# A change to a kernel

A Trainium2 kernel in raw Bass. Each change is traced through the code before it is run; then its result is given, and at the end why.

## The inputs

From the reference program:

~~~python
D_MODEL = 1024
BATCH = 1
SEQ = 512
DEPTH = 2
CHUNK = 64
N_META = 16
EPS = 1e-6
NEG_INF = -1e30
FFN_RESIDUAL = 0.5
D_FF = 2816
D_CONV = 512
CONV_WIDTH = 3
D_SSM = 512
SSM_GROUP = 16
SSM_GROUPS = D_SSM // SSM_GROUP
SSM_STATE = 64
DT_MIN = 0.001
DT_MAX = 0.1
D_IN_EVEN = 3 * D_CONV + D_SSM
D_MIX_EVEN = D_CONV + D_SSM
N_HEADS = 16
N_KV_HEADS = 4
Q_PER_KV = N_HEADS // N_KV_HEADS
HEAD_DIM = 64
D_QKV = (N_HEADS + 2 * N_KV_HEADS) * HEAD_DIM
WINDOW = 128
WINDOW_CHUNKS = WINDOW // CHUNK
N_EVEN = (DEPTH + 1) // 2
N_ODD = DEPTH // 2
kernel_name = 'hybrid_conv_s5_swa_macaron_trunk'
~~~

The reference program's inputs, by name, type and shape:

~~~text
x: float32 [1, 512, 1024]
meta_tokens: float32 [16, 1024]
norm_ff1: float32 [2, 1024]
ff1_w_gate: float32 [2, 1024, 2816]
ff1_w_up: float32 [2, 1024, 2816]
ff1_w_down: float32 [2, 2816, 1024]
norm_mix: float32 [2, 1024]
even_w_in: float32 [1, 1024, 2048]
conv_w: float32 [1, 3, 512]
ssm_lambda_re: float32 [1, 32, 64]
ssm_lambda_im: float32 [1, 32, 64]
ssm_log_step: float32 [1, 32]
ssm_b_re: float32 [1, 32, 64, 16]
ssm_b_im: float32 [1, 32, 64, 16]
ssm_c_re: float32 [1, 32, 16, 64]
ssm_c_im: float32 [1, 32, 16, 64]
ssm_d: float32 [1, 512]
glu_w: float32 [1, 512, 512]
glu_b: float32 [1, 512]
even_w_out: float32 [1, 1024, 1024]
attn_w_qkv: float32 [1, 1024, 1536]
attn_q_norm: float32 [1, 64]
attn_k_norm: float32 [1, 64]
attn_sinks: float32 [1, 16]
attn_w_o: float32 [1, 1024, 1024]
norm_ff2: float32 [2, 1024]
ff2_w_gate: float32 [2, 1024, 2816]
ff2_w_up: float32 [2, 1024, 2816]
ff2_w_down: float32 [2, 2816, 1024]
~~~

## The kernel

This version passes the check below. Parts that the changes do not touch are left out, as marked.

~~~python
import math
from contextlib import ExitStack
import concourse.bass as bass
from concourse import mybir
F32 = mybir.dt.float32
F32R = mybir.dt.float32r
I32 = mybir.dt.int32
ALU = mybir.AluOpType
ACT = mybir.ActivationFunctionType
AX_X = mybir.AxisListType.X
P = 128
ARENA = 11300
BLK = 16
UNITW = BLK * P
def trunk_program(nc, a, out, stop=None):
    SEQ, DM = a["x"].shape[1], a["x"].shape[2]
    META = a["meta_tokens"].shape[0]
    L = META + SEQ
    KD = DM // P
    DFF = a["ff1_w_gate"].shape[2]
    NF = DFF // P
    PART = [12, NF - 12]
    DC = a["conv_w"].shape[2]
    KC = DC // P
    G, ST = a["ssm_lambda_re"].shape[1:]
    H = a["ssm_b_re"].shape[3]
    T = P // H
    NCH = L // T
    GT = P // H
    NT = SEQ // P
    NH = a["attn_sinks"].shape[1]
    HD = a["attn_q_norm"].shape[1]
    NKV = (a["attn_w_qkv"].shape[2] // HD - NH) // 2
    QP = NH // NKV
    CH = 64
    BAND = P + CH
    KEYS = BAND + META
    NB = NT * NKV
    KB = KEYS - P
    EPS = 1e-6
    QSTEPS = 14
    assert ST * 2 == P and T * H == P and NCH * T == L and NH * HD == DM and META % 16 == 0
# ... lines 43 to 57 left out
    ALL = (0, L // 2, 2)
    REAL = (META, SEQ, 1)
    V_CONV = 6 * KD
    V_GLUB = V_CONV + 3 * KC
    V_QN, V_KN, NV = V_GLUB + KC, V_GLUB + KC + 1, V_GLUB + KC + 2
    with ExitStack() as ctx:
        def sb(name, shape, dt=F32):
            return ctx.enter_context(nc.sbuf_tensor(name, shape, dt))
        def sem(name):
            return ctx.enter_context(nc.semaphore(name))
        h = sb("h", [P, KD, L])
        xh = sb("xh", [P, KD, L], F32R)
        xl = sb("xl", [P, KD, L], F32R)
        act_h = sb("act_h", [P, PART[0], L], F32R)
        act_l = sb("act_l", [P, PART[0], L], F32R)
        raw = sb("raw", [P, 2, UNITW])
        wh = sb("wh", [P, 2, UNITW], F32R)
        wl = sb("wl", [P, 2, UNITW], F32R)
        t_a = sb("t_a", [P, L])
        t_b = sb("t_b", [P, L])
        t_c = sb("t_c", [P, L])
        sq = sb("sq", [P, L])
        ssq = sb("ssq", [P, L])
        r = sb("r", [P, L])
        ident = sb("ident", [P, P])
        ones = sb("ones", [P, P])
        pair_ones = sb("pair_ones", [P, P])
# ... lines 85 to 90 stand in the diff
        def carve(sizes):
            at, got = 0, []
            for n in sizes:
                got.append(arena[:, at:at + n])
                at += n
            assert at <= ARENA, at
            return got
        (v_xs, v_meta, v_vec, v_lam, v_c4, v_c2, b4, b2, small_all, pw_all) = carve(
            [NT * DM, 2 * G * H, P, 2 * P, 4 * P, 4 * P, G * H, G * H, 24 * G, 5 * (T + 1) * G])
        c4, c2 = v_meta[:, 0:G * H], v_meta[:, G * H:2 * G * H]
        bb4, bb2 = v_c4, v_c2
        v_xs = v_xs.rearrange("p (t d) -> p t d", t=NT)
        v_lam = v_lam.rearrange("p (c n) -> p c n", c=2)
        v_c4 = v_c4.rearrange("p (t n) -> p t n", t=4)
        v_c2 = v_c2.rearrange("p (t n) -> p t n", t=4)
        assert DM <= 2 * G * H
        small = small_all.rearrange("p (n g) -> p n g", g=G)
        pw = pw_all.rearrange("p (n k g) -> p n k g", n=5, g=G)
# ... lines 109 to 111 left out
        assert 3 * WCL <= NT * DM
# ... lines 113 to 115 left out
        (tab, u_t, hc, uc, u_c, blt, kloc, z, zs, y_t) = carve(
            [WTAB, L, L + 2, WP, WC, WP, WP, WC, WC, L])
# ... lines 118 to 135 left out
        va = va.rearrange("p (j n) -> p j n", j=NT)
        vb = vb.rearrange("p (j n) -> p j n", j=NT)
        s_all = s_all.rearrange("p (b n) -> p b n", b=2)
        stat = stat.rearrange("p (b k n) -> p b k n", b=2, k=8)
        rq = rq.rearrange("p (b n) -> p b n", b=2)
        nq = nq.rearrange("p (b n) -> p b n", b=2)
# ... lines 142 to 148 stand in the diff
        gated = [sem(f"gated{n}") for n in range(4)]
        act_h_done = [sem(f"act_h_done{n}") for n in range(4)]
        act_ready = [sem(f"act_ready{n}") for n in range(4)]
        sq_done, ssq_step, xh_done, x_ready = sem("sq_done"), sem("ssq_step"), sem("xh_done"), sem("x_ready")
        ssum_full, var_ready, sd_ready, r_ready = sem("ssum_full"), sem("var_ready"), sem("sd_ready"), sem("r_ready")
        prep = sem("prep")
        piece_out = [sem("piece_out0"), sem("piece_out1")]
        tab_landed, kloc_landed = sem("tab_landed"), [sem("kloc_zero"), sem("kloc_landed")]
        dve_mix = sem("dve_mix")
        xf, xe, yf, ye = sem("xbank_full"), sem("xbank_evac"), sem("ybank_full"), sem("ybank_evac")
        yah_done, ya_ready = sem("yah_done"), sem("ya_ready")
        z_step = sem("z_step")
        z_ready, yth_done, yt_ready = sem("z_ready"), sem("yth_done"), sem("yt_ready")
        krow_ready = sem("krow_ready")
        yb_prod, ybh_done, yb_ready = sem("yb_prod"), sem("ybh_done"), sem("yb_ready")
        hn_sq, hn_sum, hn_var, hn_sd, hn_ready = sem("hn_sq"), sem("hn_sum"), sem("hn_var"), sem("hn_sd"), sem("hn_ready")
        hn_step, qn_step, k_step = sem("hn_step"), sem("qn_step"), sem("k_step")
        rtok_full, rtok_ready, v_ready = sem("rtok_full"), sem("rtok_ready"), sem("v_ready")
        vmeta_full = sem("vmeta_full")
        k_cur_ready, bias_ready = sem("k_cur_ready"), sem("bias_ready")
        pn_ready = sem("pn_ready")
        s_full, s_evac, at_step, nm_ready, p_ready, es_ready = sem("s_full"), sem("s_evac"), sem("at_step"), sem("nm_ready"), sem("p_ready"), sem("es_ready")
        pt_full, pt_evac, o_full = sem("pt_full"), sem("pt_evac"), sem("o_full")
        oh_done, ol_done = sem("oh_done"), sem("ol_done")
        fin_full, fin_evac, out_done = sem("fin_full"), sem("fin_evac"), sem("out_done")
# ... lines 174 to 177 left out
        def wait(eng, s, v):
            if not isinstance(v, int) or v > 0:
                eng.wait_ge(s, v)
        def value_windows(t):
            first, second = slice(0, CH), slice(CH, P)
            at = [(va[CH:P, t, :], first), (vb[0:CH, t, :], second)]
            return at + ([(va[0:CH, t + 1, :], second)] if t + 1 < NT else [])
        def span(col):
            c0, nh, nb = col
            return slice(c0, c0 + nb * nh)
        def halves(ap, col):
            return ap[:, span(col)].rearrange("p (b n) -> p b n", b=col[2]) if col[2] > 1 else ap[:, span(col)]
# ... lines 190 to 192 left out
        def _(pool):
# ... lines 194 to 199 left out
            const(g.memset(ident[:], 0.0))
            const(g.affine_select(out=ident[:], in_=ident[:], compare_op=ALU.not_equal, fill=1.0, base=0,
                                  pattern=[[-1, P]], channel_multiplier=1))
            const(g.memset(ones[:], 1.0))
            const(g.memset(pair_ones[:], 0.0))
            const(g.memset(pair_ones[0:HD, 0:HD], 1.0))
            const(g.memset(pair_ones[HD:P, HD:P], 1.0))
            const(g.memset(sg[0:ST, :], 1.0))
            const(g.memset(sg[ST:P, :], -1.0))
            assert made[0] == 8
            n_par = 0
            for half in range(2):
                rows = slice(half * ST, (half + 1) * ST)
                re, im = a["ssm_b_re"][0].rearrange("g p h -> p g h"), a["ssm_b_im"][0].rearrange("g p h -> p g h")
                for dst, src in ((b4, (re, im)[half]), (b2, (im, re)[half])):
                    pool.dma_start(dst[rows, :].rearrange("p (g h) -> p g h", g=G), src).then_inc(par_landed, 16)
                    n_par += 1
                cols = slice(half * ST, (half + 1) * ST)
                cre, cim = (a[n][0].rearrange("(t a) h p -> (a h) t p", t=4) for n in ("ssm_c_re", "ssm_c_im"))
                for dst, src in ((v_c4, (cre, cim)[half]), (v_c2, (cim, cre)[half])):
                    pool.dma_start(dst[:, :, cols], src).then_inc(par_landed, 16)
                    n_par += 1
            pool.dma_start(small[:, 0, :], a["ssm_log_step"].partition_broadcast(P)).then_inc(par_landed, 16)
            pool.dma_start(d16[:].rearrange("p g h -> p (g h)"), a["ssm_d"].partition_broadcast(H)).then_inc(par_landed, 16)
            assert n_par + 2 == 10
            steps = [0]
            def did(ins):
                ins.then_inc(prep, 1)
                steps[0] += 1
                pool.wait_ge(prep, steps[0])
            def tt(o, x, y, op):
                did(g.tensor_tensor(o, x, y, op))
# ... lines 232 to 238 stand in the diff
            RND = 1.5 * 2.0 ** 23
            def exp_of(o, x):
                ts(S(T0), x, -180.0, ALU.max, 180.0, ALU.min)
                ts(S(KF), S(T0), 1.0 / math.log(2.0), ALU.mult)
                ts(S(KF), S(KF), RND, ALU.add)
                ts(S(KF), S(KF), -RND, ALU.add)
# ... lines 245 to 339 left out
            v3 = lambda t: t.rearrange("p (g h) -> p g h", g=G)
            bc = lambda x: x.unsqueeze(2).to_broadcast([P, G, H])
            did(g.tensor_scalar(S(T2), S(CW), sg[:, 0:1], None, ALU.mult))
            tmp5 = v3(ptmp[:, 0:G * H])
# ... lines 344 to 431 left out
            pool.dma_start(sink_t, a["attn_sinks"].partition_broadcast(P)).then_inc(sink_landed, 16)
# ... lines 433 to 446 left out
        def _(sp):
            def load_unit(c, i, sources):
                wait(sp, wl_ready, c - 1 + 2 * i)
                for src, b0, nk in sources:
                    m = src.shape[2]
                    sp.dma_start(raw[:, c % 2, b0 * P:b0 * P + nk * m].rearrange("p (k m) -> p k m", k=nk), src).then_inc(raw_landed[c % 2], 16)
            def by_rows(w):
                return w.rearrange("(k p) f -> p k f", p=P)
            def ffn_loads(n):
# ... lines 456 to 459 left out
                for nf in PART:
                    def gate_up(i):
                        for s in range(2):
                            cols = bass.ds((2 * i + s + f0) * P, P)
                            load_unit(u0 + s, i, [(wg[:, :, cols], 0, KD), (wu[:, :, cols], KD, KD)])
                    def down(i):
                        for s in range(2):
                            cols = bass.ds((2 * i + s) * P, P)
                            load_unit(u0 + nf + s, i, [(wd[:, f0:f0 + nf // 2, cols], 0, nf // 2), (wd[:, f0 + nf // 2:f0 + nf, cols], nf // 2, nf // 2)])
                    gate_up(0)
                    with sp.Fori(1, nf // 2) as i:
                        gate_up(i)
                    with sp.Fori(0, KD // 2) as i:
# ... lines 473 to 490 stand in the diff
                for s, (c0, c1) in enumerate(((3 * DC, 2 * DC), (0, DC))):
                    load_unit(MIX[0] + s, i, [(w_in[:, :, c0 + i * P:c0 + (i + 1) * P], 0, KD), (w_in[:, :, c1 + i * P:c1 + (i + 1) * P], KD, KD)])
            glu = by_rows(a["glu_w"][0])
            load_unit(GLU[0], 0, [(glu[:, 0:KC // 2, :], 0, KC // 2), (glu[:, KC // 2:KC, :], KC // 2 * KC, KC // 2)])
            def two_column_tiles(w, u0, s, i):
                load_unit(u0 + s, i, [(w[:, :, bass.ds((2 * (2 * i + s) + n) * P, P)], n * KD, KD) for n in range(2)])
            w_out = by_rows(a["even_w_out"][0])
            with sp.Fori(0, KD // 4) as i:
# ... lines 499 to 503 left out
            load_unit(ATT[0], 0, [(w_qkv[:, :, NH * HD + n * P:NH * HD + (n + 1) * P], n * KD, KD) for n in range(2)])
            v0 = (NH + NKV) * HD
            load_unit(ATT[0] + 1, 0, [(w_qkv[:, 0:KD // 2, v0:v0 + NKV * HD], 0, KD // 2), (w_qkv[:, KD // 2:KD, v0:v0 + NKV * HD], KD, KD // 2)])
            with sp.Fori(0, NKV // 2) as i:
# ... lines 508 to 510 left out
            with sp.Fori(0, KD // 4) as i:
# ... lines 512 to 514 left out
            for d in range(KD):
                sp.wait_ge(fin_evac, d + 1)
                sp.dma_start(out[0, :, d * P:(d + 1) * P].rearrange("(t p) f -> p t f", p=P),
                             arena[:, d * 512:(d + 1) * 512].rearrange("p (t f) -> p t f", t=NT)).then_inc(out_done, 16)
            sp.wait_ge(out_done, 16 * KD)
        @block.tensor
        def _(pe):
            def mm3(pair, slot, blocks, x_h, x_l, k0, col, before_last=None, n_last=1):
# ... lines 523 to 525 left out
                    if k == n - n_last and before_last:
                        before_last()
                    for q, (w, x) in enumerate(((wh, x_h), (wh, x_l), (wl, x_h))):
                        for hf in range(nb):
                            last = nc.tensor.matmul(ps[:, 2 * pair + hf, 0:nh], w[:, slot, b * P:(b + 1) * P],
                                                    x[:, k0 + k, c0 + hf * nh:c0 + (hf + 1) * nh],
                                                    start=(k == 0 and q == 0), stop=(k == n - 1 and q == 2))
# ... lines 533 to 539 stand in the diff
            def x_job(u, j, pair, slot, blocks, col, m=None, new_unit=True):
                if new_unit:
                    pe.wait_ge(wl_ready, u + 1)
                wait(pe, tile_evac, j - 1)
                before = None
                if m is not None:
                    pe.wait_ge(x_ready, KD * m + KD - 1)
                    before = lambda: pe.wait_ge(x_ready, KD * m + KD)
                mm3(pair, slot, blocks, xh, xl, 0, col, before).then_inc(tile_full, 1)
            def ffn(n, col):
                m = FFNORM[n]
                u0, j0 = FF[n]
                done = 0
                for part, nf in enumerate(PART):
                    def gate_up(i, m=None):
# ... lines 555 to 561 stand in the diff
                    with pe.Fori(1, nf // 2) as i:
                        gate_up(i)
                    u0 += nf
                    j0 += 2 * nf
                    done += nf
                    with pe.Fori(0, KD // 2) as i:
                        for s in range(2):
# ... lines 569 to 571 left out
                            mm3(s, (u0 + s) % 2, range(nf), act_h, act_l, 0, col,
                                lambda: pe.wait_ge(act_ready[n], done)).then_inc(tile_full, 1)
                    u0 += KD
                    j0 += KD
            X = ps[:, 4:6, :].rearrange("p b n -> p (b n)")
            Y = ps[:, 6:8, :].rearrange("p b n -> p (b n)")
            pe.wait_ge(consts, 8)
            pe.wait_ge(vec_landed, 13 * 16)
            nc.tensor.transpose(X[:, 0:NV], v_vec[0:NV, :], ident[0:NV, 0:NV])
# ... lines 581 to 594 stand in the diff
                    last = nc.tensor.transpose(ps[:, b, t * P:(t + 1) * P], v[:, t, :], ident[:])
            last.then_inc(init_full, 1)
            ffn(0, ALL)
            def ssm_out(i):
                pe.wait_ge(z_ready, 2 * i + 2)
                pe.wait_ge(kloc_landed[1], 16 * T * (i + 1))
# ... lines 601 to 607 left out
            def y_features(i):
# ... lines 609 to 611 left out
                for t in range(T):
                    last = nc.tensor.transpose(ps[:, 6 + t // 4, (t % 4) * NCH:(t % 4 + 1) * NCH],
                                               yv[:, t, :], ident[0:NCH, 0:NCH])
                last.then_inc(yf, 1)
            def mixer(i, m=None):
                u, j = MIX[0] + 2 * i, MIX[1] + 4 * i
                s0 = MIX[0] % 2
                x_job(u, j, 0, s0, range(KD), ALL, m)
                if m is not None:
                    token_sums(m, ALL)
                else:
                    ssm_out(i - 1)
                x_job(u, j + 1, 1, s0, range(KD, 2 * KD), ALL, new_unit=False)
                if m is None:
                    y_features(i - 1)
                pe.wait_ge(tile_evac, j + 1)
                wait(pe, xe, 4 * i)
                if m is not None:
                    pe.wait_ge(var_ready, m + 1)
                uv = u_t.rearrange("p (c t) -> p c t", t=T)
                for t in range(T):
                    last = nc.tensor.transpose(X[0:NCH, t * P:(t + 1) * P], uv[:, :, t], ident[:])
                last.then_inc(xf, 1)
                x_job(u + 1, j + 2, 0, 1 - s0, range(KD), ALL)
                pe.wait_ge(xe, 4 * i + 1)
                wait(pe, ye, 4 * i)
                for g in range(GT):
                    last = nc.tensor.transpose(ps[:, 6 + g // 4, (g % 4) * NCH:(g % 4 + 1) * NCH],
                                               uc4[0:NCH, g, :], ident[0:NCH, 0:NCH])
                last.then_inc(yf, 1)
                pe.wait_ge(tab_landed, 16 * (i + 1))
                for g in range(GT):
                    last = nc.tensor.transpose(X[:, g * P:(g + 1) * P], bl[:, g, :], ident[:])
                last.then_inc(xf, 1)
                x_job(u + 1, j + 3, 1, 1 - s0, range(KD, 2 * KD), ALL, new_unit=False)
# ... lines 647 to 655 left out
                for g in range(GT):
                    o = ps[:, 6 + g // 4, (g % 4) * NCH:(g % 4 + 1) * NCH]
                    nc.tensor.matmul(o[0:ST], blt_g[:, g, ST:P], u_g[:, g, :], start=True, stop=True)
                    last = nc.tensor.matmul(o[ST:P], blt_g[:, g, 0:ST], u_g[:, g, :], start=True, stop=True)
# ... lines 660 to 666 left out
            for k in range(KC):
# ... lines 668 to 670 left out
                mm3(k % 2, GLU[0] % 2, range(k, KC * KC, KC), act_h, act_l, 2 * KC, ALL).then_inc(tile_full, 1)
            def project(u0, j0, col, inputs):
                with pe.Fori(0, KD // 4) as i:
                    for s in range(2):
                        for n in range(2):
# ... lines 676 to 680 left out
                            mm3(n, (u0 + s) % 2, range(n * KD, (n + 1) * KD), act_h, act_l, 0, col,
                                lambda: pe.wait_ge(*inputs[1]), inputs[2]).then_inc(tile_full, 1)
            project(*WOUT, ALL, ([(ya_ready, KC), (yb_ready, KC - 1)], (yb_ready, KC), 1))
            ffn(1, ALL)
            ffn(2, ALL)
            u0, j0 = ATT
            def key_sums(t):
                pe.wait_ge(hn_sq, t + 1)
                for hf in range(2):
                    last = nc.tensor.matmul(ps[:, 4 + 2 * t + hf, 0:ALL[1]], pair_ones[:], (t_b, sq)[t][:, hf * ALL[1]:(hf + 1) * ALL[1]], start=True, stop=True)
                last.then_inc(hn_sum, 1)
            x_job(u0, j0, 0, u0 % 2, range(KD), ALL, 4)
            token_sums(4, ALL)
            x_job(u0, j0 + 1, 1, u0 % 2, range(KD, 2 * KD), ALL, new_unit=False)
            pe.wait_ge(var_ready, 5)
# ... lines 696 to 698 left out
            VW = NKV * HD
            def v_tile(bank, c0):
                for k in range(KD):
                    for q, (x, w) in enumerate(((xh, wh), (xl, wh), (xh, wl))):
                        last = nc.tensor.matmul(ps[:, bank, 0:VW], x[:, k, c0:c0 + P], w[:, slot, k * VW:(k + 1) * VW],
# ... lines 704 to 706 left out
            v_tile(0, META)
            key_sums(1)
            v_tile(1, META + P).then_inc(tile_full, 1)
            pe.wait_ge(hn_var, 1)
            pe.wait_ge(r_ready, 5)
            for t in range(NT):
                nc.tensor.matmul(ps[:, 5, t:t + 1], r[0:1, META + t * P:META + (t + 1) * P], ones[0:1, 0:1], start=True, stop=True)
            nc.tensor.matmul(ps[0:META, 5, NT:NT + 1], r[0:1, 0:META], ones[0:1, 0:1], start=True, stop=True).then_inc(rtok_full, 1)
            v_tile(4, 0).then_inc(vmeta_full, 1)
            pe.wait_ge(tile_evac, j0 + 2)
            v_tile(2, META + 2 * P)
            v_tile(3, META + 3 * P).then_inc(tile_full, 1)
            def query_part(g, t, half):
                slot = (u0 + g) % 2
                if half == 0:
# ... lines 722 to 727 left out
                for k in range(half * KD // 2, (half + 1) * KD // 2):
# ... lines 729 to 732 left out
                if half:
                    last.then_inc(tile_full, 1)
            def query_sums(g, t):
                pe.wait_ge(hn_sq, 2 + 2 * g + t + 1)
                pe.wait_ge(tile_evac, j0 + 4 + 2 * g + t + 1)
                for b in range(NT):
                    last = nc.tensor.matmul(ps[:, 2 * t, 2 * b:2 * b + 2], (t_b, sq)[t][:, b * P:(b + 1) * P], pair_ones[:, 0:P:HD], start=True, stop=True)
                last.then_inc(hn_sum, 1)
            def scores(n):
# ... lines 742 to 747 left out
                for k in range(QP):
                    rows = slice((k % 2) * HD, (k % 2 + 1) * HD)
# ... lines 750 to 752 left out
            def probs_t(n):
# ... lines 754 to 756 left out
                for k in range(QP):
                    p = s_all[:, n % 2, k * KEYS:(k + 1) * KEYS]
                    at = ((k % 2) * 2 + k // 2) * P
                    nc.tensor.transpose(ps[:, 6, at:at + P], p[:, 0:P], ident[:])
                    last = nc.tensor.transpose(ps[0:KB, 7, at:at + P], p[:, P:KEYS], ident[:])
                last.then_inc(pt_full, 1)
            def values(n):
# ... lines 764 to 767 left out
                cols = slice(g * HD, (g + 1) * HD)
                for hh in range(2):
                    o = ps[hh * HD:(hh + 1) * HD, 1 + 2 * (j % 2), 0:2 * P]
                    nc.tensor.matmul(o, va[:, j, cols], p_a[:, hh * 2 * P:(hh + 1) * 2 * P], start=True, stop=False)
                    last = nc.tensor.matmul(o, vb[0:KB, j, cols], p_b[0:KB, hh * 2 * P:(hh + 1) * 2 * P], start=False, stop=True)
                last.then_inc(o_full, 1)
            pe.wait_ge(tile_evac, j0 + 4)
            for t in range(2):
                for half in range(2):
                    query_part(0, t, half)
# ... lines 778 to 798 left out
            for d in range(KD):
                pe.wait_ge(tile_evac, FF[3][1] + FJ - KD + d + 1)
                wait(pe, fin_evac, d - 3)
                for t in range(NT):
                    last = nc.tensor.transpose(ps[:, 4 + d % 4, t * P:(t + 1) * P], h[:, d, META + t * P:META + (t + 1) * P], ident[:])
                last.then_inc(fin_full, 1)
        @block.scalar
        def _(act):
            def split_high(c, i, jobs):
                act.wait_ge(raw_landed[c % 2], 32 * (c // 2 + 1) + 32 * i)
                wait(act, tile_full, jobs)
                nc.scalar.activation(wh[:, c % 2, :], raw[:, c % 2, :], ACT.Copy).then_inc(wh_ready, 1)
            def norm_input(m, d, col, evacuated):
# ... lines 812 to 817 stand in the diff
                cols = span(col)
                act.wait_ge(var_ready, m + 1)
                nc.scalar.activation(sq[:, cols], sq[:, cols], ACT.Sqrt).then_inc(sd_ready, 1)
            def ffn(n, col):
                m = FFNORM[n]
                u0, j0 = FF[n]
                cols = span(col)
                done = 0
                for part, nf in enumerate(PART):
                    def gate_up(i, first=False):
# ... lines 828 to 834 stand in the diff
                            act.wait_ge(gated[n], k + 1)
                            nc.scalar.activation(act_h[:, s + 2 * i, cols], t_c[:, cols], ACT.Copy).then_inc(act_h_done[n], 1)
                    gate_up(0, part == 0)
                    with act.Fori(1, nf // 2) as i:
                        gate_up(i)
                    u0 += nf
                    j0 += 2 * nf
                    done += nf
                    def down(i, last=False):
                        for s in range(2):
                            if not (last and s == 1):
                                split_high(u0 + s + 1, i, j0 + s + 2 * i)
                            if part == 1 and n < 3:
                                norm_input(m + 1, s + 2 * i, col, (tile_evac, j0 + s + 2 * i + 1))
                    if part == 1 and n == 3:
                        with act.Fori(0, KD // 2 - 1) as i:
                            down(i)
                        down(KD // 2 - 1, True)
                    else:
                        with act.Fori(0, KD // 2) as i:
# ... lines 855 to 862 stand in the diff
            def gelu(i):
                act.wait_ge(xf, 4 * i + 4)
                nc.scalar.activation(yc[0:NCH].rearrange("c (t g h) -> c g t h", t=T, g=GT),
                                     X[0:NCH, :].rearrange("c (g t h) -> c g t h", t=T, g=GT), ACT.Gelu_apprx_tanh).then_inc(xe, 1)
            def y_high(i):
                act.wait_ge(ye, 4 * i + 4)
                nc.scalar.activation(act_h[:, 2 * KC + i, :], y_t, ACT.Copy).then_inc(yth_done, 1)
            def mixer(i, first):
                u, j = MIX[0] + 2 * i, MIX[1] + 4 * i
                split_high(MIX[0] + 1, i, j)
                if first:
                    root_mean(1, ALL)
# ... lines 875 to 879 left out
                if not first:
# ... lines 881 to 892 left out
            for k in range(KC):
                act.wait_ge(tile_full, GLU[1] + k + 1)
                nc.scalar.activation(halves(t_b, ALL), banks(2 * (k % 2), ALL), ACT.Sigmoid,
                                     bias=vec[:, V_GLUB + k:V_GLUB + k + 1]).then_inc(tile_evac, 1)
                act.wait_ge(yb_prod, k + 1)
                nc.scalar.activation(act_h[:, KC + k, :], t_a[:], ACT.Copy).then_inc(ybh_done, 1)
            def project(u0, j0, col, m):
                with act.Fori(0, KD // 4) as i:
                    for s in range(2):
                        split_high(u0 + s + 1, i, j0 + 2 * s + 4 * i)
                        for n in range(2):
                            norm_input(m, 2 * s + n + 4 * i, col, (tile_evac, j0 + 2 * s + n + 4 * i + 1))
            project(*WOUT, ALL, 2)
            ffn(1, ALL)
            ffn(2, ALL)
            u0, j0 = ATT
            split_high(u0 + 1, 0, j0)
            root_mean(4, ALL)
            for t in range(2):
                act.wait_ge(tile_evac, j0 + t + 1)
                if t == 1:
                    act.wait_ge(r_ready, 5)
                nc.scalar.activation((t_b, sq)[t][:], (t_a, t_c)[t][:], ACT.Square).then_inc(hn_sq, 1)
            split_high(u0 + 2, 0, j0 + 2)
            for t in range(2):
                act.wait_ge(hn_var, t + 1)
                nc.scalar.activation(s_all[:, t, 0:L], (t_b, sq)[t][:], ACT.Sqrt).then_inc(hn_sd, 1)
            act.wait_ge(rtok_ready, 2)
            act.wait_ge(tile_full, j0 + 4)
            for t in range(2, NT):
                for out_v, rows in value_windows(t):
                    last = nc.scalar.activation(out_v, ps[rows, t, 0:NKV * HD], ACT.Copy, scale=rtok[rows, t:t + 1])
            last.then_inc(tile_evac, 1)
            split_high(u0 + 3, 0, j0 + 4)
            def query_tile(g, t):
# ... lines 928 to 930 left out
                nc.scalar.activation((t_b, sq)[t][:, 0:SEQ], ps[:, 2 * t, :], ACT.Square).then_inc(hn_sq, 1)
                nc.scalar.activation(q_hat[:, g % 2, t, :], ps[:, 2 * t, :], ACT.Copy, scale=vec[:, V_QN:V_QN + 1]).then_inc(tile_evac, 1)
            def exps(n):
                st = stat[:, n % 2]
                act.wait_ge(nm_ready, n + 1)
                for k in range(QP):
                    p = s_all[:, n % 2, k * KEYS:(k + 1) * KEYS]
                    nc.scalar.activation(p, p, ACT.Exp, bias=st[:, 2, k:k + 1], accum_out=st[:, 4, k:k + 1])
# ... lines 939 to 944 left out
            def out_high(n):
                g, j = divmod(n, NT)
                act.wait_ge(o_full, n + 1)
                nc.scalar.activation(act_h[:, 2 * g:2 * g + 2, META + j * P:META + (j + 1) * P],
# ... lines 949 to 973 left out
        def _(dve):
            v = nc.vector
            def split_low(c, i):
                dve.wait_ge(wh_ready, c + 2 * i + 1)
                v.tensor_tensor(wl[:, c % 2, :], raw[:, c % 2, :], wh[:, c % 2, :].bitcast(F32), ALU.subtract).then_inc(wl_ready, 1)
            def tile(pair, col):
                return banks(2 * pair, col)
            def clear_sums(m):
# ... lines 982 to 990 stand in the diff
            def rms(m, col):
                cols = span(col)
                dve.wait_ge(ssum_full, m + 1)
                v.tensor_scalar(halves(sq, col), banks(4, col), 1.0 / DM, EPS, ALU.mult, ALU.add).then_inc(var_ready, 1)
                dve.wait_ge(sd_ready, m + 1)
                v.reciprocal(r[:, cols], sq[:, cols]).then_inc(r_ready, 1)
                dve.wait_ge(r_ready, m + 1)
            def residual(d, j, pair, scale, m, col):
# ... lines 999 to 1001 left out
                if m is not None:
                    norm_input(m, d, col)
            def ffn(n, col):
                m = FFNORM[n]
                u0, j0 = FF[n]
                cols = span(col)
                done = 0
                for part, nf in enumerate(PART):
                    def gate_up(i, first=False):
# ... lines 1011 to 1017 stand in the diff
                            dve.wait_ge(tile_full, j + 2)
                            wait(dve, act_ready[n], k)
                            v.tensor_tensor(halves(t_c, col), tile(1, col), halves(r, col), ALU.mult).then_inc(tile_evac, 1)
                            dve.wait_ge(tile_evac, j + 2)
                            dve.wait_ge(silu_done[n], k + 1)
                            v.tensor_tensor(t_c[:, cols], t_c[:, cols], t_b[:, cols], ALU.mult).then_inc(gated[n], 1)
                            dve.wait_ge(act_h_done[n], k + 1)
                            v.tensor_tensor(act_l[:, s + 2 * i, cols], t_c[:, cols], act_h[:, s + 2 * i, cols].bitcast(F32), ALU.subtract).then_inc(act_ready[n], 1)
# ... lines 1026 to 1032 left out
                    if more is not None:
                        clear_sums(more)
# ... lines 1035 to 1045 left out
                            down(i)
                    u0 += KD
                    j0 += KD
            X = ps[:, 4:6, :].rearrange("p b n -> p (b n)")
            dve.wait_ge(init_full, 1)
            v.tensor_copy(vec[:], X[:, 0:NV])
            v.tensor_copy(small[:, 1, :], X[:, P:P + G])
# ... lines 1053 to 1066 stand in the diff
            ffn(0, ALL)
            def step_mix(ins, n):
                ins.then_inc(dve_mix, 1)
                dve.wait_ge(dve_mix, n)
            def states(i):
                wait(dve, xf, 4 * i)
                four = lambda x: x.rearrange("p (b g c) -> p b g c", b=2, g=4)
# ... lines 1074 to 1087 left out
            def y_low(i):
                dve.wait_ge(yf, 4 * i + 4)
                wait(dve, yth_done, i)
# ... lines 1091 to 1093 left out
                v.tensor_tensor(act_l[:, 2 * KC + i, :], y_t, act_h[:, 2 * KC + i, :].bitcast(F32), ALU.subtract).then_inc(yt_ready, 1)
            def mixer(i, first):
                u, j = MIX[0] + 2 * i, MIX[1] + 4 * i
                if first:
# ... lines 1098 to 1101 left out
                if first:
                    rms(1, ALL)
                dve.wait_ge(tile_full, j + 1)
                v.tensor_tensor(halves(u_t, ALL), tile(0, ALL), halves(r, ALL), ALU.mult).then_inc(tile_evac, 1)
                dve.wait_ge(tile_full, j + 2)
                v.tensor_tensor(halves(t_b, ALL), tile(1, ALL), halves(r, ALL), ALU.mult).then_inc(tile_evac, 1)
                if not first:
                    y_low(i - 1)
                dve.wait_ge(tile_full, j + 3)
                v.tensor_tensor(halves(t_a, ALL), tile(0, ALL), halves(r, ALL), ALU.mult).then_inc(tile_evac, 1)
                dve.wait_ge(tile_evac, j + 3)
                step_mix(v.tensor_tensor(hc[:, 2:L + 2], t_a[:], t_b[:], ALU.mult), 5 * i + 1)
                w = lambda k: (vec[:, V_CONV + k * KC + i:V_CONV + k * KC + i + 1] if isinstance(i, int)
                               else vec[:, bass.ds(i + (V_CONV + k * KC), 1)])
                step_mix(v.tensor_scalar(t_c[:], hc[:, 0:L], w(0), None, ALU.mult), 5 * i + 2)
                for k in (1, 2):
                    step_mix(v.scalar_tensor_tensor(t_c[:], hc[:, k:L + k], w(k), t_c[:], ALU.mult, ALU.add), 5 * i + 2 + k)
# ... lines 1119 to 1122 left out
                v.tensor_tensor(halves(t_a, ALL), tile(1, ALL), halves(r, ALL), ALU.mult).then_inc(tile_evac, 1)
                dve.wait_ge(tile_evac, j + 4)
                v.tensor_tensor(t_a[:], t_a[:], t_c[:], ALU.mult).then_inc(dve_mix, 1)
                dve.wait_ge(yah_done, i + 1)
                v.tensor_tensor(act_l[:, i, :], t_a[:], act_h[:, i, :].bitcast(F32), ALU.subtract).then_inc(ya_ready, 1)
# ... lines 1128 to 1137 left out
            for k in range(KC):
                wait(dve, yb_prod, k)
                v.tensor_tensor(t_c[:], act_h[:, 2 * KC + k, :].bitcast(F32), act_l[:, 2 * KC + k, :].bitcast(F32), ALU.add).then_inc(dve_mix, 1)
                dve.wait_ge(dve_mix, 5 * KC + k + 1)
                dve.wait_ge(tile_evac, GLU[1] + k + 1)
                v.tensor_tensor(t_a[:], t_b[:], t_c[:], ALU.mult).then_inc(yb_prod, 1)
                dve.wait_ge(ybh_done, k + 1)
                v.tensor_tensor(act_l[:, KC + k, :], t_a[:], act_h[:, KC + k, :].bitcast(F32), ALU.subtract).then_inc(yb_ready, 1)
            def project(u0, j0, col, m):
                clear_sums(m)
# ... lines 1148 to 1152 left out
            project(*WOUT, ALL, 2)
            ffn(1, ALL)
            ffn(2, ALL)
            u0, j0 = ATT
            def key_var(t):
                dve.wait_ge(hn_sum, t + 1)
                v.tensor_scalar(halves((t_b, sq)[t], ALL), banks(4 + 2 * t, ALL), 1.0 / HD, EPS, ALU.mult, ALU.add).then_inc(hn_var, 1)
            def key_norm(t):
                k_in, var, y, w = (t_a, t_c)[t], (t_b, sq)[t], s_all[:, t, 0:L], k_cur[:, t, 0:L]
                dve.wait_ge(hn_sd, t + 1)
                v.reciprocal(y, y).then_inc(hn_step, 1)
# ... lines 1164 to 1170 left out
                gain = vec[:, V_KN:V_KN + 1]
                by_block = lambda x, lo, nb, a, b: x[:, lo:lo + nb * P].rearrange("p (j n) -> p j n", n=P)[:, :, a:b]
                v.scalar_tensor_tensor(k_win[:, t, :, CH:BAND], by_block(k_in, META, NT, 0, P), gain, by_block(y, META, NT, 0, P), ALU.mult, ALU.mult)
                v.scalar_tensor_tensor(k_win[:, t, 1:NT, 0:CH], by_block(k_in, META + CH, NT - 1, 0, CH), gain, by_block(y, META + CH, NT - 1, 0, CH), ALU.mult, ALU.mult)
                meta = lambda x: x[:, 0:META].unsqueeze(1).to_broadcast([P, NT, META])
                v.scalar_tensor_tensor(k_win[:, t, :, BAND:KEYS], meta(k_in), gain, meta(y), ALU.mult, ALU.mult).then_inc(hn_ready, 1)
            def current_keys(g):
                rows = slice((g % 2) * HD, (g % 2 + 1) * HD)
                if g >= 2:
                    dve.wait_ge(s_full, NT * (g - 1))
                for half in range(2):
                    last = v.tensor_copy(k_cur[half * HD:(half + 1) * HD, g % 2, :], k_win[rows, g // 2, :, :].rearrange("p j n -> p (j n)"))
# ... lines 1183 to 1195 left out
            def query_norm(g):
                var, y, w = nq[:, 0, :], rq[:, g % 2, :], nq[:, 1, :]
                qstep(v.tensor_scalar(var, var, EPS, None, ALU.add))
# ... lines 1199 to 1206 left out
            rms(4, ALL)
            for t in range(2):
                dve.wait_ge(tile_full, j0 + t + 1)
                v.tensor_tensor(halves((t_a, t_c)[t], ALL), tile(t, ALL), halves(r, ALL), ALU.mult).then_inc(tile_evac, 1)
# ... lines 1211 to 1216 left out
            v.tensor_copy(rtok[0:META, NT:NT + 1], ps[0:META, 5, NT:NT + 1]).then_inc(rtok_ready, 1)
# ... lines 1218 to 1221 left out
            v.tensor_scalar(rtok2[:, 0:NT], rtok2[:, 0:NT], 1.0 / HD, None, ALU.mult).then_inc(rtok_ready, 1)
            dve.wait_ge(tile_full, j0 + 3)
            for t in range(2):
                for out_v, rows in value_windows(t):
                    last = v.tensor_scalar(out_v, ps[rows, t, 0:NKV * HD], rtok[rows, t:t + 1], None, ALU.mult)
            last.then_inc(tile_evac, 1)
            dve.wait_ge(vmeta_full, 1)
            for t in range(NT):
                last = v.tensor_scalar(vb[CH:KB, t, :], ps[0:META, 4, 0:NKV * HD], rtok[0:META, NT:NT + 1], None, ALU.mult)
# ... lines 1231 to 1235 left out
            dve.wait_ge(sink_landed, 16)
# ... lines 1237 to 1267 left out
            def normed(n):
# ... lines 1269 to 1272 left out
                did(v.reciprocal(st[:, 7, 0:QP], st[:, 6, 0:QP]))
# ... lines 1274 to 1276 left out
            def out_low(n):
                g, j = divmod(n, NT)
                dve.wait_ge(oh_done, n + 1)
                cols = slice(META + j * P, META + (j + 1) * P)
                v.tensor_tensor(act_l[:, 2 * g:2 * g + 2, cols], ps[:, 1 + 2 * (j % 2), 0:2 * P].rearrange("p (t n) -> p t n", t=2),
                                act_h[:, 2 * g:2 * g + 2, cols].bitcast(F32), ALU.subtract).then_inc(ol_done, 1)
# ... lines 1283 to 1307 left out
            for d in range(0, KD, 2):
                dve.wait_ge(fin_full, d + 1)
                wait(dve, fin_evac, d)
                v.tensor_copy(arena[:, d * 512:(d + 1) * 512], ps[:, 4 + d % 4, :]).then_inc(fin_evac, 1)
_INS = ['x', 'meta_tokens', 'norm_ff1', 'ff1_w_gate', 'ff1_w_up', 'ff1_w_down', 'norm_mix', 'even_w_in', 'conv_w',
        'ssm_lambda_re', 'ssm_lambda_im', 'ssm_log_step', 'ssm_b_re', 'ssm_b_im', 'ssm_c_re', 'ssm_c_im', 'ssm_d',
        'glu_w', 'glu_b', 'even_w_out', 'attn_w_qkv', 'attn_q_norm', 'attn_k_norm', 'attn_sinks', 'attn_w_o',
        'norm_ff2', 'ff2_w_gate', 'ff2_w_up', 'ff2_w_down']
# ... lines 1316 to 1330 left out
~~~

## The check

Each version is built for the chip and then run in the instruction-level simulator with its race detector on. The run must end, and the outputs must be finite and agree with the reference within bounds. A version can fail by a data race, a semaphore race, a deadlock, NaN or inf, wrong values, a read of memory that it has not written, or a refusal by the build. The simulator fills memory that was never written with NaN and refuses most reads of bytes that still belong to an earlier tile.

## Change 1, to the kernel above

~~~diff
--- before.py
+++ after.py
@@ -85,6 +85,7 @@
         vec = sb("vec", [P, NV])
         sg = sb("sg", [P, 1])
         d16 = sb("d16", [H, G, H])
+        tok = sb("tok", [P, 2, 8])
         arena = sb("arena", [P, ARENA])
         ps = ctx.enter_context(nc.psum_tensor("ps", [P, 8, 512], F32))
         tabs = nc.dram_tensor("ssm_tables", (KC, P, GT * (T + 1) * H + 2 * P * GT + 3 * GT * NCH), F32, kind="Internal").ap()
@@ -142,7 +143,8 @@
         raw_landed = [sem("raw_landed0"), sem("raw_landed1")]
         wh_ready, wl_ready = sem("wh_ready"), sem("wl_ready")
         tile_full, tile_evac = sem("tile_full"), sem("tile_evac")
-        x_landed, vec_landed, par_landed, sink_landed = sem("x_landed"), sem("vec_landed"), sem("par_landed"), sem("sink_landed")
+        x_landed, vec_landed, par_landed, sink_landed = [sem(f"x_landed{t}") for t in range(NT + 1)], sem("vec_landed"), sem("par_landed"), sem("sink_landed")
+        tok_sq, tok_r, r_diag = sem("tok_sq"), sem("tok_r"), sem("r_diag")
         consts = sem("consts")
         init_full, init_evac = sem("init_full"), sem("init_evac")
         silu_done = [sem(f"silu_done{n}") for n in range(4)]
@@ -232,7 +234,7 @@
             def ts(o, x, s1, op0, s2=None, op1=None):
                 did(g.tensor_scalar(o, x, s1, s2, op0, op1) if op1 is not None else g.tensor_scalar(o, x, s1, None, op0))
             pool.wait_ge(par_landed, 160)
-            pool.wait_ge(init_evac, 10)
+            pool.wait_ge(init_evac, NT + 3)
             S = lambda k: small[:, k, :]
             (LOGST, LRE, LIM, STEP, T0, T1, T2, T3, AR, AI, TH, CQ, CW, SN, CS, MG, A8R, A8I, R8, KF, K1, K2, P1, P2) = range(24)
             tt(d16[:], d16[:], ident[0:H, 0:H].unsqueeze(1).to_broadcast([H, G, H]), ALU.mult)
@@ -473,18 +475,9 @@
                         down(i)
                     u0 += nf + KD
                     f0 += nf
-            sp.dma_start(v_vec[0:2 * KD, :], a["norm_ff1"].rearrange("l (k p) -> (l k) p", p=P)).then_inc(vec_landed, 16)
-            sp.dma_start(v_vec[2 * KD:4 * KD, :], a["norm_mix"].rearrange("l (k p) -> (l k) p", p=P)).then_inc(vec_landed, 16)
-            sp.dma_start(v_vec[4 * KD:6 * KD, :], a["norm_ff2"].rearrange("l (k p) -> (l k) p", p=P)).then_inc(vec_landed, 16)
-            sp.dma_start(v_vec[V_CONV:V_GLUB, :], a["conv_w"].rearrange("l w (k p) -> (l w k) p", p=P)).then_inc(vec_landed, 16)
-            sp.dma_start(v_vec[V_GLUB:V_QN, :], a["glu_b"].rearrange("l (k p) -> (l k) p", p=P)).then_inc(vec_landed, 16)
-            for half in range(2):
-                sp.dma_start(v_vec[V_QN:V_QN + 1, half * HD:(half + 1) * HD], a["attn_q_norm"]).then_inc(vec_landed, 16)
-                sp.dma_start(v_vec[V_KN:V_KN + 1, half * HD:(half + 1) * HD], a["attn_k_norm"]).then_inc(vec_landed, 16)
-                sp.dma_start(v_lam[0:G, 0, half * ST:(half + 1) * ST], a["ssm_lambda_re"][0]).then_inc(vec_landed, 16)
-                sp.dma_start(v_lam[0:G, 1, half * ST:(half + 1) * ST], a["ssm_lambda_im"][0]).then_inc(vec_landed, 16)
-            sp.dma_start(v_meta[0:META, :], a["meta_tokens"]).then_inc(x_landed, 16)
-            sp.dma_start(v_xs, a["x"][0].rearrange("(t p) d -> p t d", p=P)).then_inc(x_landed, 16)
+            sp.dma_start(v_meta[0:META, :], a["meta_tokens"]).then_inc(x_landed[NT], 16)
+            for t in range(NT):
+                sp.dma_start(v_xs[:, t, :], a["x"][0, t * P:(t + 1) * P, :]).then_inc(x_landed[t], 16)
             ffn_loads(0)
             w_in = by_rows(a["even_w_in"][0])
             for i in range(KC):
@@ -533,7 +526,7 @@
                 return last
             def token_sums(m, col):
                 c0, nh, nb = col
-                pe.wait_ge(ssq_step, (KD + 1) * (m + 1))
+                pe.wait_ge(ssq_step, (KD + 1) * m)
                 for hf in range(nb):
                     last = nc.tensor.matmul(ps[:, 4 + hf, 0:nh], ones[:], ssq[:, c0 + hf * nh:c0 + (hf + 1) * nh], start=True, stop=True)
                 last.then_inc(ssum_full, 1)
@@ -555,7 +548,7 @@
                         for s in range(2):
                             u, j = u0 + s + 2 * i, j0 + 2 * s + 4 * i
                             x_job(u, j, 0, (u0 + s) % 2, range(KD), col, m if s == 0 else None)
-                            if m is not None and s == 0:
+                            if m and s == 0:
                                 token_sums(m, col)
                             x_job(u, j + 1, 1, (u0 + s) % 2, range(KD, 2 * KD), col, new_unit=False)
                     gate_up(0, m if part == 0 else None)
@@ -581,14 +574,25 @@
             for c in range(2):
                 last = nc.tensor.transpose(X[:, P * (c + 1):P * (c + 1) + G], v_lam[0:G, c, :], ident[0:G, 0:G])
             last.then_inc(init_full, 1)
-            pe.wait_ge(x_landed, 32)
+            pe.wait_ge(x_landed[NT], 16)
             for d in range(KD):
-                bank = 6 if d % 2 == 0 else 4
-                wait(pe, init_evac, d)
-                for t in range(NT):
-                    nc.tensor.transpose(ps[:, bank, t * P:(t + 1) * P], v_xs[:, t, d * P:(d + 1) * P], ident[:])
-                nc.tensor.transpose(ps[:, bank + 1, 0:META], v_meta[0:META, d * P:(d + 1) * P], ident[0:META, 0:META]).then_inc(init_full, 1)
-            pe.wait_ge(init_evac, KD)
+                last = nc.tensor.transpose(ps[:, 6, d * META:(d + 1) * META], v_meta[0:META, d * P:(d + 1) * P], ident[0:META, 0:META])
+            last.then_inc(init_full, 1)
+            for t in range(NT):
+                pe.wait_ge(x_landed[t], 16)
+                if t == 2:
+                    pe.wait_ge(init_evac, 1)
+                if t == 3:
+                    pe.wait_ge(init_evac, 2)
+                for d in range(KD):
+                    last = nc.tensor.transpose(ps[:, 2 * t + d // 4, (d % 4) * P:(d % 4 + 1) * P], v_xs[:, t, d * P:(d + 1) * P], ident[:])
+                last.then_inc(init_full, 1)
+            pe.wait_ge(init_evac, NT + 1)
+            pe.wait_ge(r_diag, NT + 1)
+            for t in range(NT):
+                nc.tensor.matmul(ps[:, 4, t * P:(t + 1) * P], ones[:], t_c[:, t * P:(t + 1) * P], start=True, stop=True)
+            nc.tensor.matmul(ps[:, 5, 0:META], ones[0:META, :], t_b[0:META, 0:META], start=True, stop=True).then_inc(ssum_full, 1)
+            pe.wait_ge(init_evac, NT + 2)
             pe.wait_ge(par_landed, 160)
             for b, v in ((6, v_c4), (7, v_c2)):
                 for t in range(4):
@@ -812,6 +816,9 @@
                 cols = span(col)
                 act.wait_ge(*evacuated)
                 nc.scalar.activation(sq[:, cols], h[:, d, cols], ACT.Square).then_inc(sq_done, 1)
+                scaled_high(m, d, col)
+            def scaled_high(m, d, col):
+                cols = span(col)
                 nc.scalar.activation(xh[:, d, cols], h[:, d, cols], ACT.Copy,
                                      scale=vec[:, GAIN[m] + d:GAIN[m] + d + 1] if isinstance(d, int) else vec[:, bass.ds(d + GAIN[m], 1)]).then_inc(xh_done, 1)
             def root_mean(m, col):
@@ -828,7 +835,7 @@
                         for s in range(2):
                             j, k = j0 + 2 * s + 4 * i, done + s + 2 * i
                             split_high(u0 + s + 1, i, j)
-                            if first and s == 0:
+                            if first and s == 0 and n:
                                 root_mean(m, col)
                             act.wait_ge(tile_evac, j + 1)
                             nc.scalar.activation(t_b[:, cols], t_a[:, cols], ACT.Silu).then_inc(silu_done[n], 1)
@@ -855,8 +862,27 @@
                             down(i)
                     u0 += KD
                     j0 += KD
+            act.dma_start(v_vec[0:2 * KD, :], a["norm_ff1"].rearrange("l (k p) -> (l k) p", p=P)).then_inc(vec_landed, 16)
+            act.dma_start(v_vec[2 * KD:4 * KD, :], a["norm_mix"].rearrange("l (k p) -> (l k) p", p=P)).then_inc(vec_landed, 16)
+            act.dma_start(v_vec[4 * KD:6 * KD, :], a["norm_ff2"].rearrange("l (k p) -> (l k) p", p=P)).then_inc(vec_landed, 16)
+            act.dma_start(v_vec[V_CONV:V_GLUB, :], a["conv_w"].rearrange("l w (k p) -> (l w k) p", p=P)).then_inc(vec_landed, 16)
+            act.dma_start(v_vec[V_GLUB:V_QN, :], a["glu_b"].rearrange("l (k p) -> (l k) p", p=P)).then_inc(vec_landed, 16)
+            for half in range(2):
+                act.dma_start(v_vec[V_QN:V_QN + 1, half * HD:(half + 1) * HD], a["attn_q_norm"]).then_inc(vec_landed, 16)
+                act.dma_start(v_vec[V_KN:V_KN + 1, half * HD:(half + 1) * HD], a["attn_k_norm"]).then_inc(vec_landed, 16)
+                act.dma_start(v_lam[0:G, 0, half * ST:(half + 1) * ST], a["ssm_lambda_re"][0]).then_inc(vec_landed, 16)
+                act.dma_start(v_lam[0:G, 1, half * ST:(half + 1) * ST], a["ssm_lambda_im"][0]).then_inc(vec_landed, 16)
+            act.wait_ge(x_landed[NT], 16)
+            nc.scalar.activation(act_l[0:META, 0:2, 0:512], v_meta[0:META, :].rearrange("p (b n) -> p b n", b=2), ACT.Square, accum_out=tok[0:META, 0, NT:NT + 1]).then_inc(tok_sq, 1)
+            for t in range(NT):
+                act.wait_ge(x_landed[t], 16)
+                nc.scalar.activation(act_l[:, 0:2, 0:512], v_xs[:, t, :].rearrange("p (b n) -> p b n", b=2), ACT.Square, accum_out=tok[:, 0, t:t + 1]).then_inc(tok_sq, 1)
+            act.wait_ge(var_ready, 1)
+            nc.scalar.activation(tok[:, 0, 0:NT], tok[:, 0, 0:NT], ACT.Sqrt)
+            nc.scalar.activation(tok[0:META, 0, NT:NT + 1], tok[0:META, 0, NT:NT + 1], ACT.Sqrt).then_inc(sd_ready, 1)
+            act.wait_ge(init_evac, NT + 2)
             for d in range(KD):
-                norm_input(0, d, ALL, (init_evac, d + 2))
+                scaled_high(0, d, ALL)
             split_high(0, 0, 0)
             ffn(0, ALL)
             X = ps[:, 4:6, :].rearrange("p b n -> p (b n)")
@@ -982,9 +1008,12 @@
                 v.memset(ssq[:], 0.0).then_inc(ssq_step, 1)
             def norm_input(m, d, col):
                 cols = span(col)
-                dve.wait_ge(sq_done, KD * m + d + 1)
-                dve.wait_ge(ssq_step, (KD + 1) * m + d + 1)
+                dve.wait_ge(sq_done, KD * (m - 1) + d + 1)
+                dve.wait_ge(ssq_step, (KD + 1) * (m - 1) + d + 1)
                 v.tensor_tensor(ssq[:, cols], ssq[:, cols], sq[:, cols], ALU.add).then_inc(ssq_step, 1)
+                scaled_low(m, d, col)
+            def scaled_low(m, d, col):
+                cols = span(col)
                 dve.wait_ge(xh_done, KD * m + d + 1)
                 gain = vec[:, GAIN[m] + d:GAIN[m] + d + 1] if isinstance(d, int) else vec[:, bass.ds(d + GAIN[m], 1)]
                 v.scalar_tensor_tensor(xl[:, d, cols], h[:, d, cols], gain, xh[:, d, cols].bitcast(F32), ALU.mult, ALU.subtract).then_inc(x_ready, 1)
@@ -1011,7 +1040,7 @@
                         for s in range(2):
                             j, k = j0 + 2 * s + 4 * i, done + s + 2 * i
                             split_low(u0 + s + 1, i)
-                            if first and s == 0:
+                            if first and s == 0 and n:
                                 rms(m, col)
                             dve.wait_ge(tile_full, j + 1)
                             v.tensor_tensor(halves(t_a, col), tile(0, col), halves(r, col), ALU.mult).then_inc(tile_evac, 1)
@@ -1053,14 +1082,31 @@
             v.tensor_copy(small[:, 2, :], X[:, 2 * P:2 * P + G]).then_inc(init_evac, 1)
             dve.wait_ge(init_evac, 1)
             v.tensor_scalar(vec[:, V_QN:V_QN + 1], vec[:, V_QN:V_QN + 1], float(HD) ** -0.5, None, ALU.mult)
-            clear_sums(0)
-            for d in range(KD):
-                bank = 6 if d % 2 == 0 else 4
-                dve.wait_ge(init_full, d + 2)
-                v.tensor_copy(h[:, d, META:L], ps[:, bank, :])
-                v.tensor_copy(h[:, d, 0:META], ps[:, bank + 1, 0:META]).then_inc(init_evac, 1)
-                norm_input(0, d, ALL)
-            dve.wait_ge(init_full, KD + 2)
+            dve.wait_ge(init_full, 2)
+            v.tensor_copy(h[:, :, 0:META], ps[:, 6, 0:KD * META].rearrange("p (d n) -> p d n", d=KD)).then_inc(init_evac, 1)
+            for t in range(NT):
+                dve.wait_ge(init_full, t + 3)
+                v.tensor_copy(h[:, :, META + t * P:META + (t + 1) * P],
+                              ps[:, 2 * t:2 * t + 2, :].rearrange("p b n -> p (b n)").rearrange("p (d n) -> p d n", d=KD)).then_inc(init_evac, 1)
+            dve.wait_ge(tok_sq, NT + 1)
+            v.tensor_scalar(tok[:, 0, 0:NT], tok[:, 0, 0:NT], 1.0 / DM, EPS, ALU.mult, ALU.add)
+            v.tensor_scalar(tok[0:META, 0, NT:NT + 1], tok[0:META, 0, NT:NT + 1], 1.0 / DM, EPS, ALU.mult, ALU.add).then_inc(var_ready, 1)
+            scaled_low(0, 0, ALL)
+            scaled_low(0, 1, ALL)
+            dve.wait_ge(sd_ready, 1)
+            v.reciprocal(tok[:, 1, 0:NT], tok[:, 0, 0:NT]).then_inc(tok_r, 1)
+            v.reciprocal(tok[0:META, 1, NT:NT + 1], tok[0:META, 0, NT:NT + 1]).then_inc(tok_r, 1)
+            dve.wait_ge(tok_r, 2)
+            for t in range(NT):
+                v.tensor_scalar(t_c[:, t * P:(t + 1) * P], ident[:], tok[:, 1, t:t + 1], None, ALU.mult).then_inc(r_diag, 1)
+            v.tensor_scalar(t_b[0:META, 0:META], ident[0:META, 0:META], tok[0:META, 1, NT:NT + 1], None, ALU.mult).then_inc(r_diag, 1)
+            for d in range(2, KD):
+                scaled_low(0, d, ALL)
+            dve.wait_ge(ssum_full, 1)
+            v.tensor_copy(r[:, META:L], ps[:, 4, :])
+            v.tensor_copy(r[:, 0:META], ps[:, 5, 0:META]).then_inc(r_ready, 1)
+            dve.wait_ge(r_ready, 1)
+            dve.wait_ge(init_full, NT + 3)
             v.tensor_copy(c4, ps[:, 6, :])
             v.tensor_copy(c2, ps[:, 7, :]).then_inc(init_evac, 1)
             split_low(0, 0)
~~~

### Trace

1. Hunks in order.
- `tok` [128, 2, 8] is added to SBUF.
- `x_landed` becomes NT+1 = 5 semaphores; `tok_sq`, `tok_r`, `r_diag` are new.
- Pool waits `init_evac` NT+3 = 7 instead of 10.
- SP loses the 13 vector loads and loads x in four pieces.
- `token_sums` waits `(KD + 1) * m`; the PE skips it for m = 0.
- PE start-up: meta goes to bank 6, x tile t to banks 2t and 2t+1, and the r broadcast to banks 4 and 5.
- ACT: `scaled_high` is split out, `root_mean` is skipped for n = 0, and ACT takes the 13 DMAs, token squares and square roots.
- DVE: `scaled_low` is split out, sums shift to m-1, `rms` is skipped for n = 0, and the start-up is rewritten.

2. Space. In bytes per partition: h, xh, xl 50688; act_h, act_l 50688; raw, wh, wl 49152; six L-wide tiles 12672; three P-wide squares 1536; vec 264 (NV = 48+12+4+2 = 66); sg 4; d16 2048; arena 45200. The sum is 212252, and `tok` makes 212316. The Trainium skill's SBUF page gives about 208 KiB usable. Some 500 bytes remain, enough for small padding. Seven semaphores are added to the printed list.

3. Vector loads. Five plus two times four gives 13 DMAs, and `pe.wait_ge(vec_landed, 13 * 16)` matches. They are issued before any ACT wait, so nothing blocks them. Each x piece has its own semaphore and a wait for 16, so no two transfers can fill one count.

4. `init_full` and `init_evac` counts. The PE gives `init_full` 1 (vectors), 2 (meta), 3..6 (t = 0..3), 7 (c4/c2). DVE waits 1, 2, t+3 = 3..6, then NT+3 = 7. DVE gives `init_evac` 1 (small), 2 (meta), 3..6 (x tiles), 7 (c2). Pool waits 7, after the final copy, as 10 was before (1+8+1).

5. Can a PE write meet a DVE read in a bank?
- Vectors occupy banks 4 and 5; meta goes to 6; t = 0 to 0,1; t = 1 to 2,3.
- t = 2 writes 4,5 after `init_evac` 1, when the vector copies are done.
- t = 3 writes 6,7 after `init_evac` 2, when the meta copy is done.
- The broadcast writes 4,5 after `init_evac` 5, which is the copy of t = 2.
- c4/c2 write 6,7 after `init_evac` 6, which is the copy of t = 3.
- Meanwhile DVE copies r from 4 and 5, different banks. The first `x_job` writes 0,1 after the PE has passed 6.
Each reuse is covered by a wait.

6. Layout. For d = 5, t = 3: bank 6+1 = 7, columns 128..255, which is flat 640 = 5*128 over the two banks, and the copy views it as `(d n)` with d = 8. It lands in `h[:, 5, 400:528]`. Meta d = 7 lies at columns 112..127 of bank 6 and goes to `h[:, 7, 0:16]`. Shapes agree: [128, 8, 128] and [128, 8, 16].

7. Token squares. Input `v_xs[:, t, :]` is 1024 wide, viewed as [128, 2, 512]; the output `act_l[:, 0:2, 0:512]` fits L = 528. `v_meta` is 2*32*16 = 1024 wide. The skill's activation-table page says the accumulator adds fp32 results along the free dimension, so rounding of the F32R scratch does not enter the sum. Five ACT instructions overwrite the same scratch with no wait on one another. Does that race? Nothing reads the scratch, and the skill describes ACT as strict FIFO; its measured same-engine danger is a read after a write, which is absent here. How the detector treats bare write after write is not printed, so a small risk stays. DVE's first `act_l` write follows `tok_sq` 5.

8. `tok` chain. DVE waits `tok_sq` 5, updates columns 0..3 and column 4 rows 0..15 in place, and gives `var_ready` 1. ACT waits that, takes both roots in place, and gives `sd_ready` 1 on the second. DVE waits `sd_ready`, takes reciprocals into `tok[:, 1]`, waits `tok_r` 2, then uses them as pointer scalars. Every producer and consumer pair has a semaphore, the same-engine pair included. Rows 16..127 of column 4 are never written, and every access to that column uses `0:META`.

9. Does `scaled_low(0, 0, ALL)` before the `sd_ready` wait form a cycle? It waits `xh_done` 1. ACT reaches `scaled_high` after `var_ready` 1 (given just before by DVE) and `init_evac` 6 (given earlier by DVE). ACT needs nothing that follows on DVE, so both early calls complete. Their reads of h, written by DVE itself, are ordered through `init_evac` 6, ACT, then `xh_done`.

10. Broadcast. DVE writes four 128-wide diagonals into `t_c` and one 16x16 into `t_b`, giving `r_diag` 5. The PE waits NT+1 = 5. `ones` transposed times a diagonal yields r of token n on every partition; bank 4 holds tokens of tile t at t*128, and bank 5 holds the 16 meta tokens, with K = 16 on both operands. Regions are disjoint and each matmul starts and stops alone, so cleared bits lose nothing. DVE waits `ssum_full` 1, copies to `r[:, META:L]` and `r[:, 0:META]`, gives `r_ready` 1 and waits it. `ident` reaches DVE ordered through the PE's `consts` 8 and `init_full` 1. Later writes of `t_c` by DVE and `t_b` by ACT (after `tile_evac`) follow the `ssum_full` wait.

11. Skipped norm for m = 0. `ssum_full`, `var_ready`, `sd_ready` and `r_ready` each still rise once at start-up, so waits for m+1 = 2 at m = 1 hold. `xh_done` and `x_ready` rise 8, matching `KD * m` offsets. `x_job` with m = 0 still waits 7 and 8, since it tests `m is not None`.

12. Shifted sums. `clear_sums(0)` is gone, so `clear_sums(1)` gives `ssq_step` 1. `norm_input(1, 0)` waits 1, `norm_input(1, 7)` waits 8, and the total is 9; `token_sums(1)` waits 9. For m = 2: first wait 10, total 18, wait 18. `sq_done` at m = 1, d = 0 waits 1, and at m = 2 waits 9. The PE no longer reads ssq at m = 0, so the memset has no earlier reader. The bodies of some residual loops are left out, but they call the printed functions.

13. Reuse of the arena. c4 and c2 overwrite `v_meta`; DVE has passed `tok_sq` 5 (ACT reads done) and `init_full` 7 (PE reads done). Pool's later work follows `init_evac` 7, which carries both orders to `v_xs` as well. `act.wait_ge(init_evac, NT + 2)` also orders vec before its use as gain.

14. Weighing. No count, bank or read disagrees. The riskiest new access is the PE's reuse of banks 4 and 5 for the r broadcast, closed by `pe.wait_ge(init_evac, NT + 1)` and `pe.wait_ge(r_diag, NT + 1)`. Leftover doubt sits on the repeated ACT scratch write and the tight SBUF total. The forecast is that it will pass.

Verdict before the run: it passes the check (chance of passing: 83 in 100).

### Result

The version failed with a data race.

~~~text
RaceCondition: Single-core race (core 0)
WRITE(act_l) without proper synchronization with prior op WRITE(act_l) which is Activation instruction #14, but this WRITE is only synchronized with Activation instructions through #0.
Prior Instruction I-8585 : ACT Activation wait:S[x_landed4]>=16 out=[dt.float32r@act_l_set:[[6336, 16], [528, 2], [1, 512]], dt.float32@tok_set+4:[[16, 16], [1, 1]]] in=[dt.float32@arena_set+4096:[[11300, 16], [1, 1024]], 0, 1, 0] func=ActivationFunctionType.Square  update:S[tok_sq]++1
Current Instruction I-8587 : ACT Activation wait:S[x_landed0]>=16 out=[dt.float32r@act_l_set:[[6336, 128], [528, 2], [1, 512]], dt.float32@tok_set:[[16, 128], [1, 1]]] in=[dt.float32@arena_set:[[11300, 128], [1, 1024]], 0, 1, 0] func=ActivationFunctionType.Square  update:S[tok_sq]++1
~~~

## Trying a fix

Step 7 raised this write-after-write but dismissed it as FIFO-safe. I-8585 (meta, `x_landed4`) and I-8587 (tile 0, `x_landed0`) both write `act_l[0:META, 0:2, 0:512]`; ACT is synchronized with itself only through #0. All five squares share that scratch; disjoint `act_l` pairs remove every overlap without waits.

~~~diff
--- before.py
+++ after.py
@@ -874,8 +874,8 @@
                 act.dma_start(v_lam[0:G, 1, half * ST:(half + 1) * ST], a["ssm_lambda_im"][0]).then_inc(vec_landed, 16)
             act.wait_ge(x_landed[NT], 16)
-            nc.scalar.activation(act_l[0:META, 0:2, 0:512], v_meta[0:META, :].rearrange("p (b n) -> p b n", b=2), ACT.Square, accum_out=tok[0:META, 0, NT:NT + 1]).then_inc(tok_sq, 1)
+            nc.scalar.activation(act_l[0:META, 2 * NT:2 * NT + 2, 0:512], v_meta[0:META, :].rearrange("p (b n) -> p b n", b=2), ACT.Square, accum_out=tok[0:META, 0, NT:NT + 1]).then_inc(tok_sq, 1)
             for t in range(NT):
                 act.wait_ge(x_landed[t], 16)
-                nc.scalar.activation(act_l[:, 0:2, 0:512], v_xs[:, t, :].rearrange("p (b n) -> p b n", b=2), ACT.Square, accum_out=tok[:, 0, t:t + 1]).then_inc(tok_sq, 1)
+                nc.scalar.activation(act_l[:, 2 * t:2 * t + 2, 0:512], v_xs[:, t, :].rearrange("p (b n) -> p b n", b=2), ACT.Square, accum_out=tok[:, 0, t:t + 1]).then_inc(tok_sq, 1)
             act.wait_ge(var_ready, 1)
             nc.scalar.activation(tok[:, 0, 0:NT], tok[:, 0, 0:NT], ACT.Sqrt)
~~~

The four tiles take `act_l` slots 0 to 7 and meta takes 8 and 9, within `PART[0]` = 12, so no two squares share bytes and no space is added. DVE still waits for `tok_sq` 5 before its first `act_l` write, so the wider scratch is safe to reuse. No count changes. The remaining risk is a second fault in the rewritten start-up that this race hid, though its printed accesses appear ordered. Chance of passing: 86 in 100.

The patched version passed the check.

The pass, in the simulator and not on a chip, bears out that the shared scratch was the fault and that no second one showed. The patch cures it: the five outputs no longer overlap, and no wait is added. It gives up nothing of the change; it only takes eight more planes of `act_l`, idle at that point. The printed code shows no other place to mend.

## Why change 1 failed

The rule comes from the race detector: a write to SBUF must be synchronized with an earlier overlapping write, here even one of the same engine, ACT. The matmuls of `mm3`, which pass, write one PSUM region in turn with no wait between them, so the rule does not reach them. Before the change, start-up squares shared `sq`, but square d waited `init_evac` d + 2, which DVE gave after waiting `sq_done` d.

On a chip nobody reads the scratch before `act_l` is rewritten, so whichever square lands last, no result changes.

The trace in hindsight. Step 7 went wrong. It found the exact place, then let it go, as a small risk, with "the skill describes ACT as strict FIFO". FIFO puts no wait between one write's completion and the next write, and having no reader answers the harm to values, not the check for races. The printed code gave a hint, though the steps that rewrite `t_c` also read it. Pool's `did` waits on `prep` after each step, and DVE's `step_mix` waits on `dve_mix` even when `t_c` is rewritten by the same engine. The wait between the squares, `act.wait_ge(x_landed[t], 16)`, counts a DMA.

Step 14 then ranked the certain overlap as leftover doubt beneath the reuse of banks 4 and 5.

Step 8's "Every producer and consumer pair has a semaphore" holds for the `tok` chain, whose two square roots write separate columns.

The SBUF sum of step 2 recounts to 212316 bytes, and the build did accept the version. Step 5 says that the vectors occupy banks 4 and 5, but their transposes end at column 288 of `X`, so they write bank 4 alone; the waits it lists still cover every reuse.

To carry over. When a raw Bass change reuses one throwaway SBUF output for several instructions of one engine, look for a wait that orders each overlapping write after the completion of the one before, or give each instruction its own bytes. For such an output, queue order and the absence of a reader do not satisfy the race detector.
